# Token scales for the first norm taken from row loads of x instead of a ones-matmul, with reordered startup loads and an early run of filler matmuls

A Trainium2 kernel in Tile, reviewed for correctness before it was run.

## The reference

~~~python
import math
import numpy as np
import jax
import jax.numpy as jnp
from jax import lax
D_MODEL = 1024
BATCH = 1
SEQ = 512
DEPTH = 1
HEAD_DIM = 64
GRID_W = 64
NA_HEADS = 8
NA_WIN_ROWS = 8
NA_WIN_COLS = 16
NA_QCOL_BLOCK = 16
NA_KCOL_BLOCK = NA_QCOL_BLOCK + NA_WIN_COLS
DIL_CONFIGS = ((128, 1), (512, 4), (2048, 16))
DIL_HEADS_PER_GROUP = 4
DIL_N_GROUPS = len(DIL_CONFIGS)
DIL_QBLOCK = 64
ROT_DIM = HEAD_DIM // 4
ROPE_THETA = 500000.0
NA_WIDTH = NA_HEADS * HEAD_DIM
DIL_WIDTH = DIL_N_GROUPS * DIL_HEADS_PER_GROUP * HEAD_DIM
DIL_OUT_WIDTH = DIL_HEADS_PER_GROUP * HEAD_DIM
IN_WIDTH = 3 * NA_WIDTH + 3 * DIL_WIDTH + 2 * D_MODEL
PEER_HEADS = 8
PEER_NKEYS = 128
PEER_NEXPERTS = PEER_NKEYS * PEER_NKEYS
PEER_QDIM = 256
PEER_TOPK = 16
PEER_CHUNK = 256
PLE_DIM = 256
RMS_EPS = 1e-6
kernel_name = "hybrid_na_dilated_peer_block"
def rms_norm(x, gain):
    x32 = x.astype(jnp.float32)
    y = x32 * lax.rsqrt(jnp.mean(x32 * x32, axis=-1, keepdims=True) + RMS_EPS)
    return (y * gain.astype(jnp.float32)).astype(x.dtype)
def partial_rotary(x, pos):
    half = ROT_DIM // 2
    inv_freq = jnp.power(jnp.float32(ROPE_THETA), -jnp.arange(half, dtype=jnp.float32) * 2.0 / ROT_DIM)
    ang = pos.astype(jnp.float32)[:, None] * inv_freq[None, :]
    cos = jnp.cos(ang)[:, None, :]
    sin = jnp.sin(ang)[:, None, :]
    xr = x[..., :ROT_DIM].astype(jnp.float32)
    x1, x2 = xr[..., :half], xr[..., half:]
    rot = jnp.concatenate([x1 * cos - x2 * sin, x2 * cos + x1 * sin], axis=-1)
    return jnp.concatenate([rot.astype(x.dtype), x[..., ROT_DIM:]], axis=-1)
def _na_static(width):
    ncb = width // NA_QCOL_BLOCK
    qc = np.arange(width).reshape(ncb, NA_QCOL_BLOCK)
    kc_start = np.clip(np.arange(ncb) * NA_QCOL_BLOCK - NA_WIN_COLS // 2, 0, width - NA_KCOL_BLOCK)
    kc = kc_start[:, None] + np.arange(NA_KCOL_BLOCK)[None, :]
    cs = np.clip(qc - NA_WIN_COLS // 2, 0, width - NA_WIN_COLS)
    kcb = kc[:, None, :]
    mask = (kcb >= cs[..., None]) & (kcb < cs[..., None] + NA_WIN_COLS)
    dc_idx = np.clip(kcb - qc[..., None] + NA_WIN_COLS - 1, 0, 2 * NA_WIN_COLS - 2)
    return kc, mask, dc_idx
def neighbourhood_attention(q, k, v, rpb):
    B, S, H, dh = q.shape
    rows = S // GRID_W
    kh = min(NA_WIN_ROWS, rows)
    ncb = GRID_W // NA_QCOL_BLOCK
    kc, mask, dc_idx = _na_static(GRID_W)
    mask_j = jnp.asarray(mask)[None, None, :, :, None, :]
    qg = q.reshape(B, rows, GRID_W, H, dh)
    kg = k.reshape(B, rows, GRID_W, H, dh)
    vg = v.reshape(B, rows, GRID_W, H, dh)
    scale = HEAD_DIM ** -0.5
    def one_row(r):
        rs = jnp.clip(r - kh // 2, 0, rows - kh)
        q_row = lax.dynamic_index_in_dim(qg, r, axis=1, keepdims=False)
        k_rows = lax.dynamic_slice_in_dim(kg, rs, kh, axis=1)
        v_rows = lax.dynamic_slice_in_dim(vg, rs, kh, axis=1)
        q_cb = q_row.reshape(B, ncb, NA_QCOL_BLOCK, H, dh)
        k_cb = jnp.take(k_rows, kc, axis=2)
        v_cb = jnp.take(v_rows, kc, axis=2)
        s = jnp.einsum('bjqhd,bljkhd->bhjqlk', q_cb, k_cb).astype(jnp.float32) * scale
        dr_idx = rs + jnp.arange(kh) - r + NA_WIN_ROWS - 1
        bias = rpb[:, dr_idx][:, :, dc_idx]
        bias = bias.transpose(0, 2, 3, 1, 4).astype(jnp.float32)
        s = jnp.where(mask_j, s + bias[None], -jnp.inf)
        shp = s.shape
        pr = jax.nn.softmax(s.reshape(shp[:4] + (kh * NA_KCOL_BLOCK,)), axis=-1).reshape(shp)
        o = jnp.einsum('bhjqlk,bljkhd->bjqhd', pr.astype(v.dtype), v_cb)
        return o.reshape(B, GRID_W, H, dh)
    out = lax.map(one_row, jnp.arange(rows))
    return out.transpose(1, 0, 2, 3, 4).reshape(B, S, H * dh)
def dilated_window_attention(q, k, v, window, dilation):
    B, S, H, dh = q.shape
    n = window // (2 * dilation)
    L = S // dilation
    qbs = math.gcd(L, DIL_QBLOCK)
    nblk = L // qbs
    kbs = qbs + 2 * n
    def to_res(t):
        return t.reshape(B, L, dilation, H, dh).transpose(0, 2, 1, 3, 4)
    qr, kr, vr = to_res(q), to_res(k), to_res(v)
    pad = ((0, 0), (0, 0), (n, n), (0, 0), (0, 0))
    kp = jnp.pad(kr, pad)
    vp = jnp.pad(vr, pad)
    kidx = (np.arange(nblk) * qbs)[:, None] + np.arange(kbs)[None, :]
    kb = jnp.take(kp, kidx, axis=2)
    vb = jnp.take(vp, kidx, axis=2)
    qb = qr.reshape(B, dilation, nblk, qbs, H, dh)
    s = jnp.einsum('brnqhd,brnkhd->brnhqk', qb, kb).astype(jnp.float32) * (HEAD_DIM ** -0.5)
    qi = np.arange(qbs)[:, None]
    kj = np.arange(kbs)[None, :]
    band = (kj - qi >= 0) & (kj - qi <= 2 * n)
    m_key = kidx - n
    inside = (m_key >= 0) & (m_key < L)
    mask = band[None] & inside[:, None, :]
    s = jnp.where(jnp.asarray(mask)[None, None, :, None, :, :], s, -jnp.inf)
    lse = jax.nn.logsumexp(s, axis=-1, keepdims=True)
    pr = jnp.exp(s - lse).astype(v.dtype)
    o = jnp.einsum('brnhqk,brnkhd->brnqhd', pr, vb)
    o = o.reshape(B, dilation, L, H, dh).transpose(0, 2, 1, 3, 4).reshape(B, S, H, dh)
    lse = lse[..., 0].transpose(0, 1, 2, 4, 3).reshape(B, dilation, L, H)
    lse = lse.transpose(0, 2, 1, 3).reshape(B, S, H)
    return o, lse
def peer_ffn(h, w_query, sub_keys, expert_u, expert_v):
    B, S, D = h.shape
    T = B * S
    chunk = math.gcd(T, PEER_CHUNK)
    half = PEER_QDIM // 2
    hf = h.reshape(T // chunk, chunk, D)
    k1 = sub_keys[0].astype(jnp.float32)
    k2 = sub_keys[1].astype(jnp.float32)
    def run(hc):
        q = (hc @ w_query).reshape(chunk, PEER_HEADS, PEER_QDIM).astype(jnp.float32)
        s1 = jnp.einsum('thd,nd->thn', q[..., :half], k1)
        s2 = jnp.einsum('thd,nd->thn', q[..., half:], k2)
        v1, i1 = lax.top_k(s1, PEER_TOPK)
        v2, i2 = lax.top_k(s2, PEER_TOPK)
        cand = (v1[..., :, None] + v2[..., None, :]).reshape(chunk, PEER_HEADS, PEER_TOPK * PEER_TOPK)
        cidx = (i1[..., :, None] * PEER_NKEYS + i2[..., None, :]).reshape(chunk, PEER_HEADS, PEER_TOPK * PEER_TOPK)
        sc, pos = lax.top_k(cand, PEER_TOPK)
        eidx = jnp.take_along_axis(cidx, pos, axis=-1)
        g = jax.nn.softmax(sc, axis=-1)
        u = jnp.take(expert_u, eidx, axis=0)
        a = jnp.einsum('thkd,td->thk', u, hc).astype(jnp.float32)
        act = (jax.nn.gelu(a, approximate=False) * g).astype(hc.dtype)
        vv = jnp.take(expert_v, eidx, axis=0)
        return jnp.einsum('thk,thkd->td', act, vv)
    return lax.map(run, hf).reshape(B, S, D)
def setup_inputs(seed: int = 0) -> dict:
    key = jax.random.key(seed)
    ks = jax.random.split(key, 20)
    def nrm(k, shape, scale):
        return jax.random.normal(k, shape, jnp.float32) * scale
    def gain(k, shape):
        return 1.0 + 0.05 * jax.random.normal(k, shape, jnp.float32)
    return {
        "x": nrm(ks[0], (BATCH, SEQ, D_MODEL), 1.0),
        "p": nrm(ks[1], (DEPTH, BATCH, SEQ, PLE_DIM), 1.0),
        "norm_mix": gain(ks[2], (DEPTH, D_MODEL)),
        "w_in": nrm(ks[3], (DEPTH, D_MODEL, IN_WIDTH), D_MODEL ** -0.5),
        "qk_norm_na": gain(ks[4], (DEPTH, 2, HEAD_DIM)),
        "na_rel_bias": nrm(ks[5], (DEPTH, NA_HEADS, 2 * NA_WIN_ROWS - 1, 2 * NA_WIN_COLS - 1), 0.2),
        "qk_norm_dil": gain(ks[6], (DEPTH, 2, HEAD_DIM)),
        "w_branch_na": nrm(ks[7], (DEPTH, NA_WIDTH, D_MODEL), NA_WIDTH ** -0.5),
        "w_branch_dil": nrm(ks[8], (DEPTH, DIL_OUT_WIDTH, D_MODEL), DIL_OUT_WIDTH ** -0.5),
        "w_out": nrm(ks[9], (DEPTH, D_MODEL, D_MODEL), D_MODEL ** -0.5),
        "norm_ffn": gain(ks[10], (DEPTH, D_MODEL)),
        "peer_w_query": nrm(ks[11], (DEPTH, D_MODEL, PEER_HEADS * PEER_QDIM), D_MODEL ** -0.5),
        "peer_sub_keys": nrm(ks[12], (DEPTH, 2, PEER_NKEYS, PEER_QDIM // 2), (PEER_QDIM // 2) ** -0.5),
        "peer_expert_u": nrm(ks[13], (DEPTH, PEER_NEXPERTS, D_MODEL), D_MODEL ** -0.5),
        "peer_expert_v": nrm(ks[14], (DEPTH, PEER_NEXPERTS, D_MODEL), PEER_HEADS ** -0.5),
        "norm_ple": gain(ks[15], (DEPTH, D_MODEL)),
        "w_ple_gate": nrm(ks[16], (DEPTH, D_MODEL, D_MODEL), D_MODEL ** -0.5),
        "w_ple": nrm(ks[17], (DEPTH, PLE_DIM, D_MODEL), PLE_DIM ** -0.5),
    }
def reference(x, p, norm_mix, w_in, qk_norm_na, na_rel_bias, qk_norm_dil, w_branch_na, w_branch_dil,
              w_out, norm_ffn, peer_w_query, peer_sub_keys, peer_expert_u, peer_expert_v,
              norm_ple, w_ple_gate, w_ple):
    B, S, D = x.shape
    pos = jnp.arange(S)
    splits = [int(c) for c in np.cumsum([NA_WIDTH] * 3 + [DIL_WIDTH] * 3 + [D_MODEL])]
    n_dil_heads = DIL_N_GROUPS * DIL_HEADS_PER_GROUP
    for i in range(DEPTH):
        h = rms_norm(x, norm_mix[i])
        proj = h @ w_in[i]
        qa, ka, va, qd, kd, vd, gate_na, gate_dil = jnp.split(proj, splits, axis=-1)
        qa = rms_norm(qa.reshape(B, S, NA_HEADS, HEAD_DIM), qk_norm_na[i, 0])
        ka = rms_norm(ka.reshape(B, S, NA_HEADS, HEAD_DIM), qk_norm_na[i, 1])
        va = va.reshape(B, S, NA_HEADS, HEAD_DIM)
        out_na = neighbourhood_attention(qa, ka, va, na_rel_bias[i])
        qd = partial_rotary(rms_norm(qd.reshape(B, S, n_dil_heads, HEAD_DIM), qk_norm_dil[i, 0]), pos)
        kd = partial_rotary(rms_norm(kd.reshape(B, S, n_dil_heads, HEAD_DIM), qk_norm_dil[i, 1]), pos)
        qd = qd.reshape(B, S, DIL_N_GROUPS, DIL_HEADS_PER_GROUP, HEAD_DIM)
        kd = kd.reshape(B, S, DIL_N_GROUPS, DIL_HEADS_PER_GROUP, HEAD_DIM)
        vd = vd.reshape(B, S, DIL_N_GROUPS, DIL_HEADS_PER_GROUP, HEAD_DIM)
        outs, lses = [], []
        for g, (window, dilation) in enumerate(DIL_CONFIGS):
            o_g, lse_g = dilated_window_attention(qd[:, :, g], kd[:, :, g], vd[:, :, g], window, dilation)
            outs.append(o_g)
            lses.append(lse_g)
        wts = jax.nn.softmax(jnp.stack(lses, axis=2), axis=2)
        out_dil = jnp.sum(wts[..., None] * jnp.stack(outs, axis=2).astype(jnp.float32), axis=2)
        out_dil = out_dil.astype(x.dtype).reshape(B, S, DIL_OUT_WIDTH)
        merged = (jax.nn.sigmoid(gate_na) * (out_na @ w_branch_na[i])
                  + jax.nn.sigmoid(gate_dil) * (out_dil @ w_branch_dil[i]))
        x = x + merged @ w_out[i]
        h = rms_norm(x, norm_ffn[i])
        x = x + peer_ffn(h, peer_w_query[i], peer_sub_keys[i], peer_expert_u[i], peer_expert_v[i])
        h = rms_norm(x, norm_ple[i])
        x = x + jax.nn.sigmoid(h @ w_ple_gate[i]) * (p[i] @ w_ple[i])
    return x
_drawn_inputs = setup_inputs
def setup_inputs(seed=0):
    import zlib
    import numpy as np
    out = dict(_drawn_inputs(seed))
    spreads = {}
    factors = {'norm_mix': 3.276,
     'qk_norm_na': 4.536,
     'qk_norm_dil': 4.905,
     'norm_ple': 91.429,
     'norm_ffn': 3.878}
    for name, (base, spread) in spreads.items():
        noise = np.random.default_rng([zlib.crc32(name.encode()), seed]).standard_normal(out[name].shape)
        drawn = base * np.exp(spread * noise) if base else spread * noise
        out[name] = jnp.asarray(drawn.astype(out[name].dtype))
    for name, factor in factors.items():
        out[name] = (out[name] * factor).astype(out[name].dtype)
    return out
~~~

## The kernel before

This version passed the check below.

Parts that the change does not touch are left out, as marked.

~~~python
from contextlib import ExitStack
import numpy as np
import concourse.bass as bass
import concourse.tile as tile
from concourse import mybir
from concourse._compat import with_exitstack
from concourse.masks import make_identity
F32 = mybir.dt.float32
F32R = mybir.dt.float32r
BF16 = mybir.dt.bfloat16
U16 = mybir.dt.uint16
I32 = mybir.dt.int32
U32 = mybir.dt.uint32
AF = mybir.ActivationFunctionType
ALU = mybir.AluOpType
AX = mybir.AxisListType
PSUM = bass.MemoryType.PSUM
DRAM = bass.MemoryType.DRAM
S, D = 512, 1024
DILH = 12
LOWEST = -3.0e38
EPS = 1e-6
NK = NB = 128
NCAND = 80
GB, HEAD = 4, 1
OB = 2
NSP = 80
RATE_LAST, RATE_HEAD, AHEAD = 0.0, 0.1, 1.0
RATE_G, RATE_GATES, EARLY = 1.45, 0.3, 30.0
CPK = 8 + 2 + 2 + 32 + 128
class Side:
    def __init__(self, gen, rate=1.0):
        self.gen, self.rate, self.credit, self.alive = gen, rate, 0.0, True
    def advance(self, dt):
        self.credit += dt * self.rate
# ... lines 36 to 46 left out
def block_kernel(ctx: ExitStack, tc: tile.TileContext, a: dict):
# ... lines 48 to 52 left out
    const = ctx.enter_context(tc.tile_pool(name="const", bufs=1))
    small = ctx.enter_context(tc.tile_pool(name="small", bufs=4))
    psum = ctx.enter_context(tc.tile_pool(name="psum", bufs=1, space=PSUM))
    dram = ctx.enter_context(tc.tile_pool(name="dram", bufs=1, space=DRAM))
    wp = ctx.enter_context(tc.tile_pool(name="wp", bufs=1))
    hpool = ctx.enter_context(tc.tile_pool(name="hpool", bufs=1))
    def bank(tag, name):
        return psum.tile([128, 512], F32, tag=tag, name=name, bufs=2)
    x2_d = dram.tile([3, 128, D], F32, name="x2_d")
    ple_d = dram.tile([S, D], F32, name="ple_d")
    g_d = dram.tile([6, 128, NB, 64], F32, name="g_d")
    ge_d = dram.tile([NB, 128, 3 * 128], F32, name="ge_d")
    latest = []
    def mark(i):
        latest[:] = [i.ins]
        return i
    sides = []
# ... lines 70 to 73 left out
    def beside(gen, rate=1.0):
        s = Side(gen, rate)
        sides.append(s)
        return s
    def done(s):
# ... lines 79 to 81 left out
    class Stream:
        def __init__(self, pool, tag, raws, parts, rawpool=None):
            self.pool, self.tag, self.raws, self.parts = pool, tag, raws, parts
            self.rawpool = rawpool or pool
            self.specs, self.raw, self.cut = [], [], []
            self.taken = self.freed = 0
        def add(self, src, n, lo="v"):
            self.specs.append((src, n, lo))
        def fetch(self, most=99):
            while most and len(self.raw) < len(self.specs) and len(self.raw) < len(self.cut) + self.raws:
                most -= 1
                src, n, _ = self.specs[len(self.raw)]
                t = self.rawpool.tile([128, n, 1024 // n], F32, tag=self.tag + "r", name=self.tag + "r", bufs=self.raws)
                nc.sync.dma_start(t, src)
                self.raw.append(t)
        def pump(self, most=99):
            self.fetch()
            while most and len(self.cut) < len(self.raw) and len(self.cut) < self.freed + self.parts:
                i = len(self.cut)
                _, n, eng = self.specs[i]
                shape = [128, n, 1024 // n]
                hi = self.pool.tile(shape, F32R, tag=self.tag + "h", name=self.tag + "h", bufs=self.parts)
                lo = self.pool.tile(shape, F32R, tag=self.tag + "l", name=self.tag + "l", bufs=self.parts)
                nc.scalar.copy(hi, self.raw[i])
                if eng == "v":
                    nc.vector.tensor_sub(lo, self.raw[i], hi.bitcast(F32))
                else:
                    r, h, l = (x.rearrange("p a b -> p (a b)") for x in (self.raw[i], hi, lo))
                    for c in range(0, 1024, 256):
                        cs = slice(c, c + 256)
                        nc.gpsimd.tensor_sub(l[:, cs], r[:, cs], h[:, cs].bitcast(F32))
                self.raw[i] = None
                self.cut.append((hi, lo))
                self.fetch()
                most -= 1
        def take(self, n):
            while len(self.cut) < self.taken + n:
                before = len(self.cut)
                self.pump()
                assert len(self.cut) > before
            r = self.cut[self.taken:self.taken + n]
            self.taken += n
            return r
# ... lines 125 to 127 left out
    W = Stream(wp, "w", 3, 5)
    def mm3(ps, st, mv, start, stop):
        nc.tensor.matmul(ps, st[0], mv[0], start=start, stop=False)
        nc.tensor.matmul(ps, st[0], mv[1], start=False, stop=False)
        nc.tensor.matmul(ps, st[1], mv[0], start=False, stop=stop)
    neghalf = const.tile([128, 8], F32, name="neghalf")
    nc.vector.memset(neghalf, -0.5)
    ones2 = const.tile([128, 2], F32, name="ones2")
    nc.vector.memset(ones2, 1.0)
    def rsqrt_first(ss, n, inv, eps):
        v = small.tile([128, 8], F32, tag="rv", name="rv")[:, :n]
        r0 = small.tile([128, 8], F32, tag="r0", name="r0")[:, :n]
        nc.vector.tensor_scalar(v, ss, inv, eps, ALU.mult, ALU.add)
        nc.gpsimd.tensor_tensor(r0, v, neghalf[:, :n], ALU.pow)
        return v, r0
    def rsqrt_second(v, r0, n, out=None):
        def t(tag):
            return small.tile([128, 8], F32, tag=tag, name=tag)[:, :n]
        t1, t2, t3 = t("rt"), t("rt2"), t("rt3")
        r = t("rr") if out is None else out
        nc.vector.tensor_mul(t1, r0, r0)
        nc.vector.tensor_mul(t2, t1, v)
        nc.vector.tensor_scalar(t3, t2, -0.5, 1.5, ALU.mult, ALU.add)
        nc.vector.tensor_mul(r, r0, t3)
        return r
    win = a["w_in"][0].rearrange("(k p) c -> p k c", p=128)
# ... lines 154 to 159 left out
    def add_block(w, c0, width=512, lo="v"):
        n = 1024 // width
        for q in range(w.shape[1] // n):
            W.add(w[:, n * q:n * q + n, c0:c0 + width], n, lo[q % len(lo)])
    for b in range(3):
        add_block(win, 1536 + 512 * b)
# ... lines 166 to 180 left out
    for b in range(4):
        add_block(wq, 512 * b, lo="p" if b else "vp")
    hhi = hpool.tile([128, 8, S], F32R, name="hhi")
    hlo = hpool.tile([128, 8, S], F32R, name="hlo")
    rstd = const.tile([128, 8], F32, name="rstd")
    cpk = const.tile([128, CPK], F32, name="cpk")
# ... lines 187 to 190 left out
    ident = const.tile([128, 128], F32, name="ident")
    wks = ExitStack()
    wk = wks.enter_context(tc.tile_pool(name="wk", bufs=1, side="right"))
    xin = ExitStack()
    xp = xin.enter_context(tc.tile_pool(name="xin", bufs=1, side="right"))
    xt = xp.tile([128, 8, S], F32, name="xt")
    nc.sync.dma_start(cpk, a["cpk"])
    make_identity(nc, ident)
    ones = xp.tile([128, 128], F32, name="ones")
    nc.vector.memset(ones, 1.0)
    ssb = psum.tile([128, 512], F32, tag="C", name="ssb", bufs=2)
    nc.scalar.copy(const.tile([128, 2], F32, name="warm"), ones2)
    for k0, k1 in ((0, 1), (1, 2), (2, 4), (4, 6), (6, 8)):
        nc.sync.dma_start(xt[:, k0:k1], xr[:, k0:k1])
        if k0 != 1:
            W.fetch(1)
    sqs = []
    for k in range(8):
        nc.scalar.activation(hhi[:, k], xt[:, k], AF.Copy, scale=gmix[:, k:k + 1])
        nc.vector.scalar_tensor_tensor(hlo[:, k], xt[:, k], gmix[:, k:k + 1], hhi[:, k].bitcast(F32),
                                       op0=ALU.mult, op1=ALU.subtract)
        sq = xp.tile([128, S], F32, tag=f"xsq{k % 2}", name="xsq", bufs=2)
        if k % 2:
            nc.scalar.activation(sq, xt[:, k], AF.Square)
            nc.gpsimd.tensor_add(sqs[-1], sqs[-1], sq)
            W.pump(1)
        else:
            nc.gpsimd.tensor_mul(sq, xt[:, k], xt[:, k])
            sqs.append(sq)
    def tok_ap(t, k, kind, i):
        v = t[:, k]
        if kind == "j":
            return v[:, 128 * i:128 * i + 128]
        return v.rearrange("p (m r) -> p r m", r=4)[:, i]
    epsx = const.tile([128, 8], F32, name="epsx")
    def token_scales():
        rowt = xp.tile([1, S], F32, name="rowt")
        nc.scalar.copy(rowt, ssb[0:1])
        ps = bank("C", "ss")
        for s, kind in enumerate("rj"):
            for i in range(4):
                c = 4 * s + i
                nc.tensor.matmul(ps[:, 2 * c:2 * c + 2], tok_ap(rowt[:, None, :], 0, kind, i), ones2[0:1], start=True,
                                 stop=True)
        ss = small.tile([128, 8], F32, tag="ss", name="ss")
        nc.vector.tensor_copy(ss, ps[:, 0:16].rearrange("p (c t) -> p c t", t=2)[:, :, 0])
        v, r0 = rsqrt_first(ss, 8, 1.0 / D, EPS)
        nc.vector.tensor_scalar(epsx, v, EPS, None, ALU.mult)
        rsqrt_second(v, r0, 8, out=rstd)
    def r_of(kind, i):
        c = (4 if kind == "j" else 0) + i
        return rstd[:, c:c + 1]
    def eps_of(kind, i):
        c = (4 if kind == "j" else 0) + i
        return epsx[:, c:c + 1]
    def cell(ps, st_of, units, last, mv_of=None):
        n = units[0][0].shape[1]
        nk = n * len(units)
        for u, (hi, lo) in enumerate(units):
            for k in range(n):
                kk = u * n + k
                w = (hi[:, k], lo[:, k])
                if mv_of is None:
                    mm3(ps, st_of(kk), w, kk == 0, kk == nk - 1)
                else:
                    mm3(ps, tuple(x[:, mv_of[0]] for x in w), st_of(kk), kk == 0, kk == nk - 1)
            if last:
                W.free()
            yield 3 * n * ps.shape[-1] / 2400
    gate0 = const.tile([128, 128], F32, name="gate0")
    eidx = const.tile([128, 128], I32, name="eidx")
    iotaf = const.tile([128, 128], F32, name="iotaf")
    nc.gpsimd.iota(iotaf, pattern=[[1, 128]], base=0, channel_multiplier=0, allow_small_or_imprecise_dtypes=True)
    keys = const.tile([128, 2, 128], F32, name="keys")
    nc.sync.dma_start(keys, a["keysT"])
    def bcast_row(t, src):
        nc.sync.dma_start(t, bass.AP(tensor=src.tensor, offset=src.offset, ap=[[0, 128], [1, D]]))
    at = ExitStack()
    afix = at.enter_context(tc.tile_pool(name="afix", bufs=1))
    odil = afix.tile([128, 4, 512], F32R, name="odil")
    rb = afix.tile([128, 512], F32, name="rb")
    cg = const.tile([128, 2, 4, 16], F32, name="cg")
    sg = const.tile([128, 2, 4, 16], F32, name="sg")
    def rot_tables():
        for s in range(2):
            nc.vector.tensor_mul(cg[:, s], rot[:, 0], grot[:, s:s + 1, :].to_broadcast([128, 4, 16]))
            nc.vector.tensor_mul(sg[:, s, :, 0:8], rot[:, 1, :, 0:8], grot[:, s:s + 1, 8:16].to_broadcast([128, 4, 8]))
            nc.vector.tensor_mul(sg[:, s, :, 8:16], rot[:, 1, :, 8:16], grot[:, s:s + 1, 0:8].to_broadcast([128, 4, 8]))
    def qk_norm(ps, eps):
        q = wk.tile([128, 8, 64], F32, tag="q", name="q", bufs=2)
        nc.scalar.copy(q.rearrange("p h d -> p (h d)"), ps)
        sqt = wk.tile([128, 8, 64], F32, tag="sq", name="sq", bufs=1)
        nc.scalar.activation(sqt.rearrange("p h d -> p (h d)"), ps, AF.Square)
        ssq = small.tile([128, 8], F32, tag="ssq", name="ssq")
        nc.vector.tensor_reduce(ssq, sqt, AX.X, ALU.add)
        v, r0 = rsqrt_first(ssq, 8, 1.0 / 64, eps)
        def second():
            rr = rsqrt_second(v, r0, 8)
            qn = wk.tile([128, 8, 64], F32, tag="qn", name="qn", bufs=3)
            nc.vector.tensor_mul(qn, q, col(rr).to_broadcast([128, 8, 64]))
            return qn
        return second
    def transpose4(src, name="pt", tag="Q"):
        pt = bank(tag, name)
        for c in range(4):
            nc.tensor.transpose(pt[:, 128 * c:128 * c + 128], src[:, 128 * c:128 * c + 128], ident)
        return pt.rearrange("p (c t) -> p c t", c=4)
    def project(blocks):
# ... lines 299 to 304 left out
        for width, kind, first in blocks:
            units = W.take(8 * width // 1024)
            for i in range(4):
                ps = bank("A", "proj")[:, :width]
                for t in cell(ps, lambda k: (tok_ap(hhi, k, kind, i), tok_ap(hlo, k, kind, i)), units, i == 3):
                    if sqs:
                        nc.tensor.matmul(ssb, ones, sqs.pop(0), start=(len(sqs) == 3), stop=not sqs)
                    step += 1
                    due(step)
                    yield t
# ... lines 315 to 320 left out
    def dil_qk(b):
        def first(i, ps):
            norm = qk_norm(ps, eps_of("r", i))
            box = []
            def second():
                qn = norm()
                box.append(qn)
                for (h0, h1) in ((0, 4), (4, 8)):
                    s = 0 if (b * 8 + h0) < DILH else 1
                    t = wk.tile([128, 4, 16], F32, tag="rt", name="rt", bufs=2)
                    nc.vector.tensor_mul(t[:, :, 0:8], qn[:, h0:h1, 8:16],
# ... lines 332 to 334 left out
                    t2 = wk.tile([128, 4, 16], F32, tag="rt2", name="rt2", bufs=2)
                    nc.vector.tensor_mul(t2, qn[:, h0:h1, 0:16], cg[:, s, i:i + 1, :].to_broadcast([128, 4, 16]))
                    nc.vector.tensor_add(qn[:, h0:h1, 0:16], t2, t)
            def third():
                pt = transpose4(box[0].rearrange("p h d -> p (h d)"))
                for c0 in (0, 2):
                    s = 0 if (b * 4 + c0) < DILH // 2 else 1
                    nc.scalar.activation(dqk[b][:, c0:c0 + 2, 128 * i:128 * i + 128], pt[:, c0:c0 + 2], AF.Copy,
                                         scale=gdil[:, s:s + 1])
# ... lines 344 to 350 left out
    dilp = dils.enter_context(tc.tile_pool(name="dilp", bufs=1))
    dqk = [dilp.tile([128, 4, 512], F32, name=f"dqk{b}") for b in range(3)]
    dv = [dilp.tile([128, 4, w], F32, name=f"dv{w}") for w in (512, 256)]
    dmask = dils.enter_context(tc.tile_pool(name="dmask", bufs=1))
    m12 = dmask.tile([128, 4, 128], F32, name="m12")
    m7 = dmask.tile([128, 7, 128], F32, name="m7")
    def scales():
        nc.sync.dma_start(m12, a["mask12"])
        nc.sync.dma_start(m7, a["mask7"])
        token_scales()
        rot_tables()
        rb_ps = bank("C", "rb_ps")
        for j in range(4):
            nc.tensor.transpose(rb_ps[:, 128 * j:128 * j + 128], r_of("j", j).to_broadcast([128, 128]), ident)
        nc.scalar.copy(rb, rb_ps)
    def after_scales(f):
        def first(i, ps):
            if i == 0:
                scales()
            return f(i, ps)
        return first
    for _ in project([(512, "r", after_scales(dil_qk(0))), (512, "r", dil_qk(1)), (512, "r", dil_qk(2)),
                      (512, "r", dil_v(0, 512)), (256, "r", dil_v(1, 256))]):
        pass
    xin.close()
# ... lines 376 to 383 left out
    def pipeline(items):
        pairs = [items[x:x + 2] for x in range(0, len(items), 2)]
        n = len(pairs)
        depth = max(len(x) for x in items)
        for t in range(n + depth - 1):
            dt = 0.0
# ... lines 390 to 395 left out
    nap = nas.enter_context(tc.tile_pool(name="nap", bufs=1, side="right"))
    nqz = nap.tile([128, 4, 2, 512], F32, name="nqz")
    nkk = nap.tile([128, 4, 512], F32, name="nkk")
    for par in range(2):
        nc.gpsimd.memset(nqz[64 - 64 * par:128 - 64 * par, :, par], 0.0)
    nv = nap.tile([128, 4, 512], F32, name="nv")
    def na_qk(s):
        def first(i, ps):
            norm = qk_norm(ps, eps_of("j", i))
            box = []
            def third():
# ... lines 407 to 411 left out
                for par in range(2):
                    rows = slice(64 * par, 64 * par + 64)
                    nc.scalar.activation(nqz[rows, :, par, cols], pt[rows], AF.Copy, scale=gna[rows, 0:1])
            return [(3, lambda: box.append(norm())), (7, third)]
        return first
    def na_v(i, ps):
        nc.scalar.activation(nv[:, i], ps, AF.Copy, scale=r_of("j", i))
    na_proj = beside(project([(512, "j", na_qk(0)), (512, "j", na_qk(1)), (512, "j", na_v)]), 1.45)
    def dil_items(i):
        nmx = small.tile([128, 3, 4], F32, tag="nmx", name="nmx", bufs=2)
        sums = small.tile([128, 3, 4], F32, tag="sums", name="sums", bufs=2)
        ub = []
        def u_of(head):
            if not ub:
                ub.extend([bank("C", "u0"), bank("C", "u1")])
            return ub[head // 8][:, 64 * (head % 8):64 * (head % 8) + 64]
        def item(heads, wide):
            st = {}
            def scores():
                sp = st["sp"] = bank("P", "sp")
                if wide:
                    nc.tensor.matmul(sp, dq(heads[0], i), dk(heads[0], 0, 4), start=True, stop=True)
                else:
                    for x, h in enumerate(heads):
                        nc.tensor.matmul(sp[:, 128 * x:128 * x + 128], dq(h, i), dk(h, i, i + 1), start=True, stop=True)
                sc = st["sc"] = wk.tile([128, 512], F32, tag="sc", name="sc", bufs=3)
                scv = sc.rearrange("p (h n) -> p h n", h=4)
                if wide:
                    h = heads[0]
                    nc.vector.scalar_tensor_tensor(sc, sp, 0.125, m7[:, 3 - i:7 - i].rearrange("p r n -> p (r n)"),
                                                   op0=ALU.mult, op1=ALU.add)
                    nc.vector.tensor_reduce(nmx[:, 0, h:h + 1], sc, AX.X, ALU.max, negate=True)
                    nc.scalar.activation(sc, sc, AF.Exp, bias=nmx[:, 0, h:h + 1], accum_out=sums[:, 0, h:h + 1])
                else:
                    nc.vector.scalar_tensor_tensor(sc, sp, 0.125, m12.rearrange("p h n -> p (h n)"),
                                                   op0=ALU.mult, op1=ALU.add)
                    nc.vector.tensor_reduce(nmx.rearrange("p g (x e) -> p e g x", e=2)[:, heads[0] % 2, 1:3],
                                            sc.rearrange("p (g x n) -> p g x n", g=2, x=2), AX.X, ALU.max, negate=True)
                    for x, h in enumerate(heads):
                        nc.scalar.activation(scv[:, x], scv[:, x], AF.Exp, bias=nmx[:, h // 4, h % 4:h % 4 + 1],
                                             accum_out=sums[:, h // 4, h % 4:h % 4 + 1])
                return 0.85
            def turn():
                pt = bank("Q", "ptp")
                for x in range(4):
                    nc.tensor.transpose(pt[:, 128 * x:128 * x + 128], st["sc"][:, 128 * x:128 * x + 128], ident)
                pT = st["pT"] = wk.tile([128, 512], F32, tag="pT", name="pT", bufs=2)
                nc.scalar.copy(pT, pt)
                return 0.43
            def values():
                pT = st["pT"]
                for x in range(4):
                    px = pT[:, 128 * x:128 * x + 128]
                    if wide:
                        nc.tensor.matmul(u_of(heads[0]), px, dvs(heads[0], x), start=(x == 0), stop=(x == 3))
                    else:
                        nc.tensor.matmul(u_of(heads[x]), px, dvs(heads[x], i), start=True, stop=True)
                return 0.43
            return [scores, turn, values]
        def mix():
            def t(tag, shape):
                return small.tile(shape, F32, tag=tag, name=tag, bufs=2)
# ... lines 474 to 486 left out
            o = dmask.tile([128, 4, 64], F32, tag="o", name="o")
            o2 = dmask.tile([128, 4, 64], F32, tag="o2", name="o2")
            for g in range(3):
                src = (ub[0][:, :256], ub[0][:, 256:], ub[1][:, :256])[g].rearrange("p (h d) -> p h d", h=4)
                nc.vector.tensor_mul(o2 if g else o, src, col(wgt[:, g]).to_broadcast([128, 4, 64]))
                if g:
                    nc.vector.tensor_add(o, o, o2)
            o = o.rearrange("p h d -> p (h d)")
            def out():
                po = bank("Q", "po")
                for c in range(2):
                    nc.tensor.transpose(po[:, 128 * c:128 * c + 128], o[:, 128 * c:128 * c + 128], ident)
                pov = po[:, :256].rearrange("p (c t) -> p c t", c=2)
                oh = odil[:, 0:2].rearrange("p c (m r) -> p r c m", r=4)[:, i]
                ol = odil[:, 2:4].rearrange("p c (m r) -> p r c m", r=4)[:, i]
                nc.scalar.copy(oh, pov)
                nc.vector.tensor_sub(ol, pov, oh.bitcast(F32))
                return 0.2
            outs_later.append(out)
        items = [item([h], True) for h in range(4)] + [item([4 + e, 6 + e, 8 + e, 10 + e], False) for e in range(2)]
        last = items[-1][2]
        def values_and_mix():
# ... lines 509 to 511 left out
        def flush_then(f):
            def g():
                c = f()
                while outs_later:
                    c += outs_later.pop()()
                return c
            return g
# ... lines 519 to 527 left out
    afix2 = at.enter_context(tc.tile_pool(name="afix2", bufs=1))
    onahi = afix2.tile([128, 4, 512], F32R, name="onahi")
    onalo = afix2.tile([128, 4, 512], F32R, name="onalo")
    gts = ExitStack()
    gt = gts.enter_context(tc.tile_pool(name="gt", bufs=1)).tile([128, 2, 8, 512], F32, name="gt")
    last_exp = []
    nvs = [wk.tile([128, 512], F32, tag="qn", name="nvs", bufs=3) for _ in range(3)]
    for s in range(3):
        nc.sync.dma_start(nvs[s][0:64], nv[64:128, s])
        nc.sync.dma_start(nvs[s][64:128], nv[0:64, s + 1])
    def na_items(j):
        k0 = (0, 64, 192, 256)[j]
        vs = ((nv[:, 0], nv[:, 1]), (nvs[0], nvs[1]), (nvs[1], nvs[2]), (nv[:, 2], nv[:, 3]))[j]
        nk, n = 2, 256
        src = a[f"nab{(0, 1, 1, 3)[j]}"]
        sums = small.tile([128, 8], F32, tag="nsum", name="nsum", bufs=2)
        nm = small.tile([128, 8], F32, tag="nnm", name="nnm", bufs=2)
        box = {}
        def bias(hp):
            t = box["nab", hp] = wk.tile([128, 2, 256], F32, tag="q", name="nab", bufs=2)
            nc.sync.dma_start(t, src[:, 2 * hp:2 * hp + 2])
        def item(h):
            def scores():
                if h == 0:
                    bias(0)
                if h % 2 == 0 and h < 6:
                    bias(h // 2 + 1)
                sp = bank("P", "sp")[:, :n]
                nc.tensor.matmul(sp, nqz[:, h // 2, h % 2, 128 * j:128 * j + 128], nkk[:, h // 2, k0:k0 + n],
                                 start=True, stop=True)
                sc = box["sc", h] = wk.tile([128, 512], F32, tag="sc", name="sc", bufs=3)[:, :n]
                nc.vector.scalar_tensor_tensor(sc, sp, 0.125, box["nab", h // 2][:, h % 2], op0=ALU.mult, op1=ALU.add)
                nc.vector.tensor_reduce(nm[:, h:h + 1], sc, AX.X, ALU.max, negate=True)
                last_exp[:] = [nc.scalar.activation(sc, sc, AF.Exp, bias=nm[:, h:h + 1],
                                                    accum_out=sums[:, h:h + 1]).ins]
                return n * 4 / 2400
            def turn():
                pt = bank("Q", "ptp")[:, :n]
                for c in range(nk):
                    nc.tensor.transpose(pt[:, 128 * c:128 * c + 128], box["sc", h][:, 128 * c:128 * c + 128], ident)
                pT = box["pT", h] = wk.tile([128, 512], F32, tag="pT", name="pT", bufs=2)[:, :n]
                nc.scalar.copy(pT, pt)
                return nk * 0.107
            def values():
                if "uo" not in box:
                    box["uo"] = bank("C", "uo")
                for c in range(nk):
                    nc.tensor.matmul(box["uo"][:, 64 * h:64 * h + 64], box["pT", h][:, 128 * c:128 * c + 128],
                                     vs[c][:, 64 * h:64 * h + 64], start=(c == 0), stop=(c == nk - 1))
                if h == 7:
                    rs = small.tile([128, 8], F32, tag="nrs", name="nrs")
                    nc.vector.reciprocal(rs, sums)
                    o = wk.tile([128, 8, 64], F32, tag="sq", name="no", bufs=1)
                    nc.vector.tensor_mul(o, box["uo"].rearrange("p (h d) -> p h d", h=8),
                                         col(rs).to_broadcast([128, 8, 64]))
                    def out():
                        pt = transpose4(o.rearrange("p h d -> p (h d)"))
                        oh = onahi[:, :, 128 * j:128 * j + 128]
                        nc.scalar.copy(oh, pt)
                        nc.vector.tensor_sub(onalo[:, :, 128 * j:128 * j + 128], pt, oh.bitcast(F32))
                        return 0.43
                    outs_later.append(out)
                c = nk * 0.107
                if h == 1:
                    while outs_later:
                        c += outs_later.pop()()
                return c
            return [scores, turn, values]
        return [item(h) for h in range(8)]
    outs_later = []
    def tcell(ps, units, c, src, last, cols=slice(0, S)):
        yield from cell(ps, lambda k: tuple(x[:, k, cols] for x in src), units, last,
                        mv_of=(slice(128 * c, 128 * c + 128),))
    def gates():
        for g in range(2):
            for b in range(2):
                units = W.take(4)
                for c in range(4):
                    ps = bank("A", "gt")
                    yield from tcell(ps, units, c, (hhi, hlo), c == 3)
                    nc.vector.tensor_mul(gt[:, g, 4 * b + c], ps, rb)
    s = beside(gates(), RATE_G)
    pipeline([it for j in range(4) for it in na_items(j)])
    while outs_later:
        outs_later.pop()()
    done(s)
    nas.close()
    wks.close()
    def square(src, junk, total):
        nc.scalar.activation(junk, src, AF.Square, accum_out=total)
    def norm_parts(src, gain, hn, ssh, cols, tag="Q"):
        ssn = small.tile([128, 1], F32, tag="ssn", name="ssn")
        nc.vector.tensor_add(ssn, ssh[:, 0:1], ssh[:, 1:2])
        v, r0 = rsqrt_first(ssn, 1, 1.0 / D, EPS)
        r = rsqrt_second(v, r0, 1)
        for half in range(2):
            cs = slice(512 * half, 512 * half + 512)
            nc.vector.scalar_tensor_tensor(hn[:, cs], src[:, cs], r, gain[:, cs], op0=ALU.mult, op1=ALU.mult)
        yield
        for half in range(2):
            pt = transpose4(hn[:, 512 * half:512 * half + 512], tag=tag)
            ks = slice(4 * half, 4 * half + 4)
            nc.scalar.copy(hhi[:, ks, cols], pt)
            nc.vector.tensor_sub(hlo[:, ks, cols], pt, hhi[:, ks, cols].bitcast(F32))
    def top16(pool, vout, iout, src, width):
        mark(nc.vector.max(vout[:, 0:8], src))
        nc.vector.max_index(iout[:, 0:8], vout[:, 0:8], src)
        t = pool.tile([128, 128], F32, tag="tmp", name="tmp", bufs=2)[:, :width]
        nc.vector.match_replace(t, vout[:, 0:8], src, LOWEST)
        nc.vector.max(vout[:, 8:16], t)
        nc.vector.max_index(iout[:, 8:16], vout[:, 8:16], t)
    gps = ExitStack()
    gp = gps.enter_context(tc.tile_pool(name="gp", bufs=1, side="right"))
    h2n = gp.tile([128, D], F32, name="h2n")
    acc0 = gp.tile([128, D], F32, name="acc0")
    a0 = gp.tile([128, 128], F32, name="a0")
    act0 = gp.tile([128, 128], F32, name="act0")
    x2s = ExitStack()
    x2p = x2s.enter_context(tc.tile_pool(name="x2p", bufs=1, side="right"))
    x2 = x2p.tile([128, 4, D], F32, name="x2")
    gffn = x2p.tile([128, D], F32, name="gffn")
    for n in range(4):
        nc.sync.dma_start(x2[:, n], a["x"][128 * n:128 * n + 128])
    bcast_row(gffn, a["norm_ffn"])
    def run(gen):
        for dt in gen:
            tick(dt)
    for b in range(2):
        units = W.take(1)
        for c in range(4):
            g = gt[:, 1, 4 * b + c]
            with tc.issue_after(last_exp[0]):
                nc.scalar.activation(g, g, AF.Sigmoid)
            ps = bank("Q", "p2")
            run(tcell(ps, units, c, (odil, odil[:, 2:4]), c == 3))
            nc.vector.tensor_mul(g, ps, g)
# ... lines 664 to 675 left out
    ss2 = x2p.tile([128, 4, 2], F32, name="ss2")
    for b in range(2):
        cols = slice(512 * b, 512 * b + 512)
        units = W.take(4)
        for n in range(4):
# ... lines 681 to 685 left out
            square(y[:, cols], x2p.tile([128, 512], F32, tag="junk", name="junk", bufs=2), ss2[:, n, b:b + 1])
            if b:
                if n:
                    nc.scalar.dma_start(x2_d[n - 1], y)
                hn = x2p.tile([128, D], F32, tag="hn", name="hn", bufs=2) if n else h2n
# ... lines 691 to 695 left out
    gel = ctx.enter_context(tc.tile_pool(name="gel", bufs=1))
    V = Stream(None, "v", 2, 3, gel)
    stp0 = ExitStack()
    stp = stp0.enter_context(tc.tile_pool(name="st", bufs=1))
    val = stp.tile([128, 4, 2, 8, 16], F32, name="val")
    idx = stp.tile([128, 4, 2, 8, 16], U16, name="idx")
    io16 = stp.tile([128, 16, 64], BF16, name="io16")
# ... lines 703 to 712 left out
    def select_tiles():
        return (stp.tile([128, 8, NCAND], F32, tag="cand", name="cand"),
                stp.tile([128, 8, 16], F32, tag="best", name="best"), stp.tile([128, 8, 16], U32, tag="pos", name="pos"))
    def select_steps(pool, tiles, val, idx, out, ready=False):
        def t(tag, dt=F32, bufs=1):
            return pool.tile([128, 8, 16], dt, tag=tag, name=tag, bufs=bufs)
# ... lines 719 to 730 left out
        es = small.tile([128, 8], F32, tag="es8", name="es8", bufs=2)
        nc.vector.tensor_reduce(es, d, AX.X, ALU.add)
        er = small.tile([128, 8], F32, tag="er8", name="er8", bufs=2)
# ... lines 734 to 736 left out
        A, B = t("hi3", U32), t("lo3", U32)
# ... lines 738 to 748 left out
        for half, r in ((0, i16), (1, j16)):
            fi = pool.tile([128, 2, 16, 4, 2], BF16, tag="fi", name="fi", bufs=2)
# ... lines 751 to 753 left out
            for h0 in range(0, 8, 4):
                E = pool.tile([128, 16, 64], BF16, tag="E", name="E", bufs=2)
# ... lines 756 to 766 left out
    def experts0():
# ... lines 768 to 773 left out
        def gather(u):
            if u < len(units):
                kind, c = units[u]
                t = tiles[u] = gp.tile([128, D], F32, tag="gath", name="gath", bufs=3)
# ... lines 778 to 781 left out
        for u, (kind, c) in enumerate(units):
            left[0] = len(units) - u
            with tc.issue_after(latest[0]):
                gather(u + 2)
                t = tiles.pop(u)
                if kind == "u":
                    nc.vector.scalar_tensor_tensor(t, t, 1.0, h2n, op0=ALU.mult, op1=ALU.mult,
                                                   accum_out=a0[:, c:c + 1])
                    if c % 16 == 15:
                        cs = slice(c - 15, c + 1)
                        ge = gp.tile([128, 16], F32, tag="ge0", name="ge0", bufs=2)
# ... lines 793 to 798 left out
    for b in range(2):
        units = W.take(1)
        for n in range(4):
# ... lines 802 to 804 left out
            for c in range(0, 512, 256):
                po = gel.tile([128, 384], F32, tag="ge", name="po", bufs=3)[:, :256]
# ... lines 807 to 812 left out
    tq = tqs.enter_context(tc.tile_pool(name="tq", bufs=1))
    later = []
    for b in range(4):
        units = W.take(4)
        for c in range(4):
            ps = bank("A", "qp")
            run(tcell(ps, units, c, (hhi, hlo), c == 3))
            qT = tq.tile([128, 512], F32, tag="qT", name="qT", bufs=3)
            nc.scalar.copy(qT, ps)
            def scores(head=2 * b + c // 2, half=c % 2, qT=qT):
# ... lines 823 to 826 left out
                sk = tq.tile([128, 4, 128], F32, tag="sk", name="sk", bufs=3)
# ... lines 828 to 843 left out
    def up(b):
# ... lines 845 to 852 left out
        ge = gel.tile([128, 384], F32, tag="ge", name="ge", bufs=3)
# ... lines 854 to 875 left out
    big = stp0.enter_context(tc.tile_pool(name="big", bufs=1))
    sel0 = stp.tile([128, 2, 128], F32, name="sel0")
    ahead_side = beside(ahead(), AHEAD)
    OG, BG, TH = 8, 4, 64
    NG = 128 // OG
    iob = big.tile([128, 128], BF16, name="iob")
# ... lines 882 to 891 left out
    for n in range(3):
        sel = [big.tile([128, 128], F32, tag=f"sel{s}", name="sel", bufs=1) for s in range(3)]
        run(select_steps(stp, select_tiles(), val[:, n + 1], idx[:, n + 1], sel))
        T = big.tile([128, NG, 5, OG, 2], BF16, tag="iT", name="iT", bufs=2)
# ... lines 896 to 904 left out
        for q in range(NG):
            tq_ = OG * q % TH
            if tq_ == 0:
                stage = big.tile([128, 128, TH], F32, tag="stage", name="stage", bufs=1)
            Tq = T[:, q].rearrange("p s t o -> p (s t o)")
            o = big.tile([128, 2, OG * 128], BF16, tag="o", name="o", bufs=OB)
# ... lines 911 to 913 left out
            m = big.tile([128, 3, OG * 128], BF16, tag="m", name="m", bufs=OB)
# ... lines 915 to 942 left out
    dn = dns.enter_context(tc.tile_pool(name="dn", bufs=1))
# ... lines 944 to 946 left out
    def act(b, ge):
        if b % GB == 0:
            Gs[:] = [dn.tile([128, 384 // TH, GB, TH], F32, tag="G", name="G", bufs=2)]
            loads[:] = [nc.sync.dma_start(Gs[0], g_d[:, :, b:b + GB].rearrange("s p b t -> p s b t")).ins]
        G = Gs[0][:, :, b % GB]
        if ge is None:
            ge = dn.tile([128, 384], F32, tag="gr", name="gr", bufs=4)
# ... lines 954 to 956 left out
        ahi = dn.tile([128, 384], F32R, tag="ahi", name="ahi", bufs=3)
        nc.scalar.copy(ahi, ge)
        alo = dn.tile([128, 384], F32R, tag="alo", name="alo", bufs=3)
# ... lines 960 to 987 left out
    fin = fs.enter_context(tc.tile_pool(name="fin", bufs=1))
    gple = fin.tile([128, D], F32, name="gple")
# ... lines 990 to 992 left out
    for n in range(1, 4):
        x3[n] = fin.tile([128, D], F32, name=f"x3{n}")
# ... lines 995 to 997 left out
    def norm(n):
# ... lines 999 to 1002 left out
        hn = fin.tile([128, D], F32, tag="hn", name="hn", bufs=2)
        ss3 = small.tile([128, 2], F32, tag="ss3", name="ss3")
# ... lines 1005 to 1011 left out
    def gated(b, n, units):
# ... lines 1013 to 1016 left out
        pl = fin.tile([128, 512], F32, tag="pl", name="pl", bufs=2)
        with tc.issue_after(late):
            nc.sync.dma_start(pl, ple_d[128 * n:128 * n + 128, cols])
        sg_ = fin.tile([128, 512], F32, tag="sg", name="sg", bufs=1)
# ... lines 1021 to 1049 left out
def layout(inputs):
    f=np.float32
    A={n: np.ascontiguousarray(np.asarray(v)) for n,v in inputs.items()}
# ... lines 1053 to 1067 left out
    out["cpk"]=np.ascontiguousarray(np.concatenate([
        A["norm_mix"][0].reshape(8,128).T, np.tile(gn.T,(2,1)),
        np.stack([np.tile(np.concatenate([f1,gd[s,16:]]),2) for s in range(2)],1),
        np.broadcast_to(gd[:,:16].reshape(1,32),(128,32)), out.pop("rot").reshape(128,128)],1))
    NEG=f(-1e30); tok=t.reshape(128,4).T
# ... lines 1073 to 1086 left out
def kernel(**inputs):
# ... lines 1088 to 1093 left out
    aps = {n: nc.dram_tensor(n, v.shape, _mybir.dt.from_np(v.dtype), kind="ExternalInput").ap()
           for n, v in arrays.items()}
    aps["out"] = nc.dram_tensor("out", (S, D), F32, kind="ExternalOutput").ap()
# ... lines 1097 to 1105 left out
~~~

## The change

The per-token sum of squares for the first RMS norm used to come from squared columns of the transposed x, summed over partitions by a matmul with ones and turned back into columns by tiny matmuls. Now the rows of x are loaded again with tokens on partitions, and one Square activation with `accum_out` yields each column directly. The "r" scales are made before the projections and the "j" scales during the second block. Masks, keys and row loads are queued behind chosen weight loads, and 14 bf16 matmuls keep the tensor engine busy while the first data arrives.

~~~diff
--- before.py
+++ after.py
@@ -82,18 +82,18 @@
     class Stream:
         def __init__(self, pool, tag, raws, parts, rawpool=None):
             self.pool, self.tag, self.raws, self.parts = pool, tag, raws, parts
             self.rawpool = rawpool or pool
-            self.specs, self.raw, self.cut = [], [], []
+            self.specs, self.raw, self.cut, self.dmas = [], [], [], []
             self.taken = self.freed = 0
         def add(self, src, n, lo="v"):
             self.specs.append((src, n, lo))
         def fetch(self, most=99):
             while most and len(self.raw) < len(self.specs) and len(self.raw) < len(self.cut) + self.raws:
                 most -= 1
                 src, n, _ = self.specs[len(self.raw)]
                 t = self.rawpool.tile([128, n, 1024 // n], F32, tag=self.tag + "r", name=self.tag + "r", bufs=self.raws)
-                nc.sync.dma_start(t, src)
+                self.dmas.append(nc.sync.dma_start(t, src).ins)
                 self.raw.append(t)
         def pump(self, most=99):
             self.fetch()
             while most and len(self.cut) < len(self.raw) and len(self.cut) < self.freed + self.parts:
@@ -195,49 +195,42 @@
     xp = xin.enter_context(tc.tile_pool(name="xin", bufs=1, side="right"))
     xt = xp.tile([128, 8, S], F32, name="xt")
     nc.sync.dma_start(cpk, a["cpk"])
     make_identity(nc, ident)
-    ones = xp.tile([128, 128], F32, name="ones")
-    nc.vector.memset(ones, 1.0)
-    ssb = psum.tile([128, 512], F32, tag="C", name="ssb", bufs=2)
+    idle = xp.tile([128, 512], BF16, name="idle")
+    nc.vector.memset(idle, 1.0)
+    idle_ps = bank("Q", "idle")
+    for _ in range(14):
+        nc.tensor.matmul(idle_ps, idle[:, :128], idle, start=True, stop=True)
     nc.scalar.copy(const.tile([128, 2], F32, name="warm"), ones2)
     for k0, k1 in ((0, 1), (1, 2), (2, 4), (4, 6), (6, 8)):
         nc.sync.dma_start(xt[:, k0:k1], xr[:, k0:k1])
         if k0 != 1:
             W.fetch(1)
-    sqs = []
     for k in range(8):
         nc.scalar.activation(hhi[:, k], xt[:, k], AF.Copy, scale=gmix[:, k:k + 1])
         nc.vector.scalar_tensor_tensor(hlo[:, k], xt[:, k], gmix[:, k:k + 1], hhi[:, k].bitcast(F32),
                                        op0=ALU.mult, op1=ALU.subtract)
-        sq = xp.tile([128, S], F32, tag=f"xsq{k % 2}", name="xsq", bufs=2)
         if k % 2:
-            nc.scalar.activation(sq, xt[:, k], AF.Square)
-            nc.gpsimd.tensor_add(sqs[-1], sqs[-1], sq)
             W.pump(1)
-        else:
-            nc.gpsimd.tensor_mul(sq, xt[:, k], xt[:, k])
-            sqs.append(sq)
     def tok_ap(t, k, kind, i):
         v = t[:, k]
         if kind == "j":
             return v[:, 128 * i:128 * i + 128]
         return v.rearrange("p (m r) -> p r m", r=4)[:, i]
     epsx = const.tile([128, 8], F32, name="epsx")
-    def token_scales():
-        rowt = xp.tile([1, S], F32, name="rowt")
-        nc.scalar.copy(rowt, ssb[0:1])
-        ps = bank("C", "ss")
-        for s, kind in enumerate("rj"):
-            for i in range(4):
-                c = 4 * s + i
-                nc.tensor.matmul(ps[:, 2 * c:2 * c + 2], tok_ap(rowt[:, None, :], 0, kind, i), ones2[0:1], start=True,
-                                 stop=True)
-        ss = small.tile([128, 8], F32, tag="ss", name="ss")
-        nc.vector.tensor_copy(ss, ps[:, 0:16].rearrange("p (c t) -> p c t", t=2)[:, :, 0])
-        v, r0 = rsqrt_first(ss, 8, 1.0 / D, EPS)
-        nc.vector.tensor_scalar(epsx, v, EPS, None, ALU.mult)
-        rsqrt_second(v, r0, 8, out=rstd)
+    def token_scales(kind):
+        c = 4 if kind == "j" else 0
+        rows = a["x"].rearrange("(m r) d -> r m d", r=4) if kind == "r" else a["x"].rearrange("(j m) d -> j m d", j=4)
+        ss = small.tile([128, 4], F32, tag="ss", name="ss")
+        for i in range(4):
+            t = xp.tile([128, D], F32, tag="xrow", name="xrow", bufs=2)
+            with tc.issue_after(W.dmas[3 if kind == "r" else -1]):
+                nc.sync.dma_start(t, rows[i])
+            nc.scalar.activation(t, t, AF.Square, accum_out=ss[:, i:i + 1])
+        v, r0 = rsqrt_first(ss, 4, 1.0 / D, EPS)
+        nc.vector.tensor_scalar(epsx[:, c:c + 4], v, EPS, None, ALU.mult)
+        rsqrt_second(v, r0, 4, out=rstd[:, c:c + 4])
     def r_of(kind, i):
         c = (4 if kind == "j" else 0) + i
         return rstd[:, c:c + 1]
     def eps_of(kind, i):
@@ -261,9 +254,8 @@
     eidx = const.tile([128, 128], I32, name="eidx")
     iotaf = const.tile([128, 128], F32, name="iotaf")
     nc.gpsimd.iota(iotaf, pattern=[[1, 128]], base=0, channel_multiplier=0, allow_small_or_imprecise_dtypes=True)
     keys = const.tile([128, 2, 128], F32, name="keys")
-    nc.sync.dma_start(keys, a["keysT"])
     def bcast_row(t, src):
         nc.sync.dma_start(t, bass.AP(tensor=src.tensor, offset=src.offset, ap=[[0, 128], [1, D]]))
     at = ExitStack()
     afix = at.enter_context(tc.tile_pool(name="afix", bufs=1))
@@ -306,10 +298,8 @@
             units = W.take(8 * width // 1024)
             for i in range(4):
                 ps = bank("A", "proj")[:, :width]
                 for t in cell(ps, lambda k: (tok_ap(hhi, k, kind, i), tok_ap(hlo, k, kind, i)), units, i == 3):
-                    if sqs:
-                        nc.tensor.matmul(ssb, ones, sqs.pop(0), start=(len(sqs) == 3), stop=not sqs)
                     step += 1
                     due(step)
                     yield t
                 later += [(step + n, f) for n, f in first(i, ps) or ()]
@@ -353,24 +343,27 @@
     dv = [dilp.tile([128, 4, w], F32, name=f"dv{w}") for w in (512, 256)]
     dmask = dils.enter_context(tc.tile_pool(name="dmask", bufs=1))
     m12 = dmask.tile([128, 4, 128], F32, name="m12")
     m7 = dmask.tile([128, 7, 128], F32, name="m7")
-    def scales():
-        nc.sync.dma_start(m12, a["mask12"])
-        nc.sync.dma_start(m7, a["mask7"])
-        token_scales()
-        rot_tables()
+    def late_scales():
+        token_scales("j")
+        with tc.issue_after(W.dmas[-1]):
+            nc.sync.dma_start(m12, a["mask12"])
+            nc.sync.dma_start(m7, a["mask7"])
+            nc.sync.dma_start(keys, a["keysT"])
         rb_ps = bank("C", "rb_ps")
         for j in range(4):
             nc.tensor.transpose(rb_ps[:, 128 * j:128 * j + 128], r_of("j", j).to_broadcast([128, 128]), ident)
         nc.scalar.copy(rb, rb_ps)
-    def after_scales(f):
+    def ahead_of(f, before):
         def first(i, ps):
             if i == 0:
-                scales()
+                before()
             return f(i, ps)
         return first
-    for _ in project([(512, "r", after_scales(dil_qk(0))), (512, "r", dil_qk(1)), (512, "r", dil_qk(2)),
+    rot_tables()
+    token_scales("r")
+    for _ in project([(512, "r", dil_qk(0)), (512, "r", ahead_of(dil_qk(1), late_scales)), (512, "r", dil_qk(2)),
                       (512, "r", dil_v(0, 512)), (256, "r", dil_v(1, 256))]):
         pass
     xin.close()
     def dq(head, i):
~~~

## The check

The check is the build for the chip, then a run in the instruction-level simulator with its race detector on. The run must end, and the outputs must be finite and agree with the reference within bounds. The ways it can end:

A. it passes
B. a data race: two accesses to the same memory (SBUF, PSUM or DRAM) that nothing orders, a PSUM bank conflict among them
C. a semaphore race: a wait that different increments can meet, or an increment or clear that is not ordered with a wait and can change what the wait sees
D. deadlock or hang: instructions wait on each other for ever, whether the build finds the cycle, the simulator stops, or the run times out
E. NaN or inf turns up in an output or on the way
F. wrong values: finite, but they differ from the reference by more than the check allows
G. a read of memory that was never written or still holds another tile's data, or an access out of bounds
H. the build refuses the kernel: no space, an operand or instruction that the hardware rules do not allow, or a check of the builder such as low-precision accumulation
I. the chip stops the program with an error

## The review, before the run

**Token layout of the new sums.** `tok_ap` for "r" takes columns `"p (m r) -> p r m"` at index i, so partition m holds token 4m+i. The new view `"(m r) d -> r m d"` gives `rows[i][m]` = x[4m+i], which is the same token. For "j", `"(j m) d -> j m d"` gives x[128i+m], matching `v[:, 128*i:128*i+128]`. `a["x"]` is two-dimensional, because `x2[:, n]` is loaded from `a["x"][128*n:128*n+128]`. The columns of `rstd` and `epsx` stay at r → 0..3 and j → 4..7, as `r_of` and `eps_of` expect.

**Written before read.** `token_scales("r")` and `rot_tables()` are traced before `project`, so columns 0..3, `cg` and `sg` exist before `dil_qk(0)`. The j half is written in `late_scales`, at i == 0 of block 1. Its readers are the `rb` transposes just after it, then `na_qk`, `na_v` and `gates`, all traced later. `m12` and `m7` are read only in `dil_items`, and `keys` only in the later PEER scoring. All four columns of `ss` are filled before `rsqrt_first` reads them.

**`W.dmas[3]`.** With `raws` = 3, the four `W.fetch(1)` calls produce three loads. Each of the four `W.pump(1)` calls cuts one tile and fetches one more, giving 4 cut and 7 fetched with `parts` = 5. The list therefore has 7 entries when `token_scales("r")` runs, so index 3 is valid. `V` also gets a `dmas` list from the same constructor.

**Deadlock through `issue_after`.** This place deserves the least trust. A row load is placed behind `W.dmas[3]` or `W.dmas[-1]`. That weight load waits for a raw slot, hence for an earlier cut, hence perhaps for matmuls that free hi/lo slots. `fetch` and `pump` trace a load or a cut only when `cut` and `freed` already allow it, so every edge points backward in the code. The `rb` transposes wait for j rows behind `W.dmas[-1]`, but nothing that load needs is traced after them. No cycle results. The edge is between instructions on the sync engine, as intended.

**Slots.** `xrow` has two buffers, and each tile has one DMA and one in-place Square. The third load waits for the first Square. `rv` and `r0` have four buffers. The j call completes its pair at once, and `qk_norm`'s delayed `second` runs three steps after its `first`, before the next cell ends four steps later. At most about two are live.

**Space.** The old `xp` held `xt` plus 0.5 + 8 + 2 KiB per partition (`ones`, four `xsq`, `rowt`). The new one holds `xt` plus 1 + 8 KiB (`idle`, two `xrow`). `xin.close()` still comes after the last j use.

**PSUM.** `idle_ps` is an ordinary "Q" bank of 512 fp32 columns, written only by TensorE and fully started by each matmul. It is never read, so it cannot collide with another engine's read. Its next owner is a "Q" transpose, also on TensorE. `ssb` and `ss` no longer take "C" banks. `idle` is fully written by the memset before use, so no NaN enters. bf16 operands with an fp32 output are legal. A written and unread tile already exists in `warm`.

**Races.** Each DMA-to-Square, Square-to-DMA and Square-to-Vector pair goes through pool tiles, which Tile orders. x in DRAM is only read.

**Numerics.** `accum_out` with Square is already used by `square`, and in-place ACT with an accumulator by the Exp calls. The sum runs over 1024 fp32 squares. The Newton step and the `EPS` product are unchanged, with n = 4 slices of equal shape. Rounding differs only around fp32 level.

**Removed names.** In the visible code `ones`, `ssb`, `sqs`, `scales` and `after_scales` have no remaining use. `ones2` stays for `warm`.

Chances: A 93%, B 1%, C 0.5%, D 2%, E 0.5%, F 1%, G 0.5%, H 1%, I 0.5%.

Forecast: A

## The result

The version passed the check. It also gave the right result on a Trainium2 chip.

## Which parts matter

Each of these was run through the same check:

- the change without its part at lines 95 to 201 (from `nc.sync.dma_start(t, src)`) of the kernel before: was refused by the build ("IndexError: list index out of range /   line 1089, in kernel: block_kernel(tc, aps) /   line 362, in block_kernel: token_scales("r")")

## Why

The version passed, so the account below says which lines hold it up. One left-out run bears on it directly.

**The recorded loads.** `token_scales` names `W.dmas[3 if kind == "r" else -1]`. The entry comes from `self.dmas.append(nc.sync.dma_start(t, src).ins)`. Without the part at lines 95 to 201, the build stopped with "IndexError: list index out of range" at `token_scales("r")`, because `dmas` stayed empty.

With the append, the count is firm. The four `W.fetch(1)` calls make three loads, since the last finds `len(self.raw) < len(self.cut) + self.raws` false at 3 < 0 + 3. The `W.pump(1)` calls at k = 1, 3, 5, 7 each cut one unit and fetch one more. The list holds seven loads at the call, and index 3 is the fourth. Index 7 would fail at build in the same way (not run).

**The queueing edges.** In code order the weight load stands first and the row load after it; the row load is the waiter. The fourth weight load reuses a raw slot, so it waits for the first cut, and that cut is traced ahead of its fetch inside `pump`. The third `xrow` load waits for the first `Square`, traced two trips earlier. In `late_scales`, `W.dmas[-1]` is the latest weight load already traced, and `fetch` traces a load only when `len(self.raw) < len(self.cut) + self.raws`. Each of these waits therefore points backward. An edge to a load traced only after its waiter could close a cycle, but `dmas` can hold no such load.

**Tokens against columns.** For "r", `"(m r) d -> r m d"` puts token 4m+i on partition m. This is what `tok_ap` gives with `"p (m r) -> p r m"`. For "j", both sides give token 128i+m. Swapping the two patterns would give every token except 0 and 511 another token's norm. `nv` and `gt` take the "j" scale directly, through `r_of("j", i)` and `rb`, so finite wrong values would be the expected result (not run).

**When each half is ready.** `token_scales("r")` and `rot_tables()` precede `project`. The "j" columns are written in `late_scales`, at i == 0 of the second block, and read next by the `rb` transposes and later by `na_qk` and `na_v`. `xin.close()` comes after the loop, so `xrow` is still open for the "j" call. Calling `late_scales` after `xin.close()` would use a closed pool (not run).

**The filler matmuls.** `idle` is wholly written by `nc.vector.memset(idle, 1.0)` before it is read. All fourteen matmuls use `start=True` on one "Q" tile, `idle_ps`, that nothing reads. Without the memset the matmuls would read a tile that nothing had written, which the check counts as a failure (not run).

**Numerics.** The accumulator sums 1024 non-negative squares, so there is no cancellation, and the `rsqrt` steps are unchanged apart from n = 4.

**Not settled.** The left-out run shows only that the record is needed while the kernel is built. No run isolates the edges, the row patterns or the filler matmuls. The left-out lines of `project`, `dil_qk` and `W.free` were not traced.

## On a chip

The version also gave the right result on a Trainium2 chip, so correctness there rests on that run, whose number of executions is not stated. Whether the fourteen filler matmuls warm the tensor engine is a question of timing that no run shown answers; the Trainium skill's TensorE clock-gate page puts the warm-up at about 3.4 µs of sustained activity, in a window that does not restart with the kernel.

## The review in hindsight

The forecast of A was right. Two steps carried it. One was the count of seven recorded loads at `token_scales("r")`, which made `W.dmas[3]` valid. The other was "every edge points backward in the code", drawn from the guards in `fetch` and `pump`. The left-out run confirms that the first mattered: with the list never filled, the build fails at exactly that call. The match of `"(m r) d -> r m d"` with `tok_ap` closed the main route to wrong values.

One step was put more firmly than the printed code allows. "`qk_norm`'s delayed `second` runs three steps after its `first`" is shown only for `na_qk`, by `return [(3, lambda: box.append(norm())), (7, third)]`. The lag for `dil_qk`, which is the one beside `late_scales`, is among the left-out lines. The slot count for `rv` and `r0` was therefore partly an inference, and nothing in the result contradicts it.

## What to carry to other kernels

When instructions are queued behind an entry of a list filled during tracing, count the entries at the very line that indexes it; an empty list, or one too short for a fixed index, stops the build, while index -1 takes whichever entry was added last. Then check that the named instruction, and everything it waits for, is traced before its waiter. When a statistic is moved to another layout, work out which token each partition and column holds in the old form and in the new one, for every variant.
